# A change to a kernel

A Trainium2 kernel in raw Bass. Each change is traced through the code before it is run; then its result is given, and at the end why.

## The inputs

From the reference program:

~~~python
D_MODEL = 1024
BATCH = 1
SEQ = 512
DEPTH = 1
DEC_BATCH = 1
DEC_SEQ = 32
PAST_LEN = 512
CHUNK = 64
GLA_HEADS = 4
GLA_DV = D_MODEL // 2 // GLA_HEADS
GLA_DK = GLA_DV // 2
GLA_GATE_RANK = 16
GLA_TAU = 16.0
GLA_WIDTH = GLA_HEADS * GLA_DV
SWA_HEAD_DIM = 64
SWA_Q_HEADS = D_MODEL // 2 // SWA_HEAD_DIM
SWA_KV_HEADS = 2
SWA_GROUP = SWA_Q_HEADS // SWA_KV_HEADS
SWA_WIDTH = SWA_Q_HEADS * SWA_HEAD_DIM
WINDOW = 128
WINDOW_CHUNKS = WINDOW // CHUNK
MIX_WIDTH = GLA_WIDTH + SWA_WIDTH
N_GROUPS = 4
EXPERTS_PER_GROUP = 8
EXPERT_FF = 256
TOP_K_INNER = 2
DEEPNORM_ALPHA = (2.0 * DEPTH) ** 0.25
DEEPNORM_BETA = (8.0 * DEPTH) ** -0.25
LN_EPS = 1e-5
NEG_INF = -1e30
IN_SPLITS = (GLA_HEADS * GLA_DK, GLA_HEADS * GLA_DK, GLA_WIDTH, GLA_WIDTH, GLA_GATE_RANK,
             SWA_WIDTH, SWA_KV_HEADS * SWA_HEAD_DIM, SWA_KV_HEADS * SWA_HEAD_DIM)
IN_WIDTH = sum(IN_SPLITS)
kernel_name = "hymba_gla_swa_sink_hmoe_deepnorm_adaln_stream_step"
~~~

The reference program's inputs, by name, type and shape:

~~~text
x_prompt: float32 [1, 512, 1024]
x_sample: float32 [1, 32, 1024]
c_prompt: float32 [1, 1024]
c_sample: float32 [1, 1024]
state_gla: float32 [1, 1, 4, 64, 128]
cache_swa_k: float32 [1, 1, 128, 2, 64]
cache_swa_v: float32 [1, 1, 128, 2, 64]
ada_w: float32 [1, 1024, 6144]
ada_b: float32 [1, 6144]
w_in: float32 [1, 1024, 2320]
gla_a2_w: float32 [1, 16, 256]
gla_a2_b: float32 [1, 256]
gla_norm_w: float32 [1, 128]
swa_sinks: float32 [1, 8]
w_o: float32 [1, 1024, 1024]
ln1_g: float32 [1, 1024]
ln1_b: float32 [1, 1024]
router_g_w: float32 [1, 1024, 4]
router_g_b: float32 [1, 4]
router_e_w: float32 [1, 4, 1024, 8]
router_e_b: float32 [1, 4, 8]
moe_w_gate: float32 [1, 4, 8, 1024, 256]
moe_w_up: float32 [1, 4, 8, 1024, 256]
moe_w_down: float32 [1, 4, 8, 256, 1024]
ln2_g: float32 [1, 1024]
ln2_b: float32 [1, 1024]
~~~

## The kernel

This version passes the check below. Parts that the changes do not touch are left out, as marked.

~~~python
import concourse.bass as bass
from concourse import mybir
from contextlib import ExitStack
def hymba_stream_step(nc, x_prompt, x_sample, c_prompt, c_sample, state_gla, cache_swa_k, cache_swa_v,
                      ada_w, ada_b, w_in, gla_a2_w, gla_a2_b, gla_norm_w, swa_sinks, w_o, ln1_g, ln1_b,
                      router_g_w, router_g_b, router_e_w, router_e_b, moe_w_gate, moe_w_up, moe_w_down,
                      ln2_g, ln2_b,
                      y_prompt, y_sample, state_prompt, k_prompt, v_prompt, state_sample, k_sample, v_sample):
    f32, i32, bf16 = mybir.dt.float32, mybir.dt.int32, mybir.dt.bfloat16
    f32r = mybir.dt.float32r
    ALU = mybir.AluOpType
    ACT = mybir.ActivationFunctionType
    AX = mybir.AxisListType
    P = 128
    D = x_prompt.shape[2]
    KD = D // P
    LP, LS = x_prompt.shape[1], x_sample.shape[1]
    T = LP + LS
    NP = LP // P
    NT = NP + 1
    ROWS = [P] * NP + [LS]
    CH = 64
    NCH = LP // CH
    H, DK, DV = state_gla.shape[2:]
    HD = cache_swa_k.shape[4]
    NQ = swa_sinks.shape[1]
    WIN = cache_swa_k.shape[2]
    KW = WIN + P
    NG, NE = router_g_w.shape[2], router_e_w.shape[3]
    E = NG * NE
    FF = moe_w_gate.shape[4]
    NF = FF // P
    ALPHA = 2.0 ** 0.25
    EPS = 1e-5
    O_GQ, O_GK, O_GV, O_GR, O_GA = 0, H * DK, 2 * H * DK, 2 * H * DK + H * DV, 2 * H * DK + 2 * H * DV
    RANK = gla_a2_w.shape[1]
    O_SQ = O_GA + RANK
    O_SK = O_SQ + NQ * HD
    O_SV = O_SK + 2 * HD
    UC = 256
    C = 64
    PAIRS = 2 * T
    NOV = PAIRS // (C + 1)
    OVT = (T - 1) // C
    NBLK = E + NOV
    EMPTY = 4096
    R = 5
    HALF = D // 2
    mod_d = nc.dram_tensor("mod_scratch", [2, 6 * D], f32).ap()
    h2_d = nc.dram_tensor("h2_scratch", [2 * T, HALF], f32).ap()
    acc_d = nc.dram_tensor("sum_rows", [2 * T, HALF], f32).ap()
    def cols(w, c, n):
        return w[:, c:c + n].rearrange("(k p) n -> p k n", p=P)
    NR = 6
# ... lines 55 to 57 left out
    NA = 6 * D // UC
    LEAD = [0, 2, 1, 3]
    for p in LEAD:
        units += [("ada", 2 * p), ("ada", 2 * p + 1)]
    WIN_UNITS = ["gq", "gk", "sq0", "sq1", "kv", "gv0", "gv1", "gr0", "gr1"]
# ... lines 63 to 74 left out
    with ctx:
        def sb(name, shape, dt=f32):
            return ctx.enter_context(nc.sbuf_tensor(name, shape, dt))
        def sem(name):
            return ctx.enter_context(nc.semaphore(name))
        bank = [ctx.enter_context(nc.psum_tensor(f"bank{i}", [P, 512], f32)) for i in range(8)]
        def place_r(name, shape):
            with nc.sbuf_tensor(name, shape, f32r) as t:
                return t
# ... lines 84 to 94 left out
        S = sb("S", [P, NCH + 3, 2, DV])
# ... lines 96 to 104 left out
        shsc = sb("shsc", [P, 4 * KD])
        wga = sb("wga", [P, KD, RANK])
        a2w = sb("a2w", [RANK, H * DK])
        a2b = sb("a2b", [P, H * DK])
# ... lines 109 to 118 left out
        before = sb("before", [P, P])
# ... lines 120 to 145 left out
        def early_sb(name, shape):
            return early.enter_context(nc.sbuf_tensor(name, shape, f32))
        hL = place_r("h_low", [P, KD, T])
        areaA = early_sb("areaA", [P, KD, T])
        hT, mixT = areaA, areaA
        areaB = early_sb("areaB", [P, 8 * T * 2])
        GW = 2 * T
        def area_b(i, n=1):
            return areaB[:, i * GW:(i + n) * GW]
# ... lines 155 to 159 left out
        gv = areaC[:, 0:NT * H * DV].rearrange("p (j n) -> p j n", j=NT)
        wga_r = areaC_r[:, 9 * D:9 * D + 2 * KD * RANK].rearrange("p (i k n) -> p i k n", i=2, k=KD)
        wH = [ring_r[:, NR - 1, :], S_r[:, 2 * DV:2 * DV + KD * UC]]
        gt2st = areaC[0:98, 7 * D:7 * D + UC]
        grg = areaC[:, NT * 512:2 * NT * 512].rearrange("p (j n) -> p j n", j=NT)
        PT = areaC[:, 7 * D:9 * D].rearrange("p (h b q) -> p h b q", h=NQ, b=2)
# ... lines 166 to 197 left out
        pe_c, c_ex, cs_ready = sem("c_transposed"), sem("c_exp"), sem("cs_ready")
        pe_xt, xt_ev = sem("x_transposed"), sem("xT_evacuated")
        ada_ev, pe_sc, h_ready = sem("mod_evacuated"), sem("mod_transposed"), sem("h_ready")
        pe_t, t_ev = sem("proj_T_done"), sem("proj_T_evacuated")
# ... lines 202 to 234 left out
        sc_ready = sem("scale_shift_ready")
        h_high, h_low, ga_high = sem("h_high_parts"), sem("h_low_parts"), sem("ga_high")
        iw_h, iw_l = sem("proj_weights_high"), sem("proj_weights_low")
        s_gt1, s_gt2 = sem("gt1_rows"), sem("gt2_rows")
        block = ctx.enter_context(nc.Block())
        def tok(j):
            return slice(P * j, P * j + ROWS[j])
        def shift_of(k, b):
            return shsc[:, 2 * k + b:2 * k + b + 1]
        def scale_of(k, b):
            return shsc[:, 2 * (KD + k) + b:2 * (KD + k) + b + 1]
        def place(n):
            return n % NR1 if n < N0 else n % NR
        def slot(n):
            return ring[:, place(n), :]
# ... lines 250 to 264 left out
        NDMA = [len(unit_src(*u)) for u in units]
        def full_count(n):
            return sum(16 * NDMA[m] for m in range(n % NR1, n + 1, NR1))
# ... lines 268 to 271 left out
        SLOT_W = 3 * KD * UC
        def wslot(k):
            if k < 2:
                return ring[:, 3 * k:3 * k + 3, :].rearrange("p r n -> p (r n)")
            return late_w[:, (k - 2) * SLOT_W:(k - 1) * SLOT_W]
        def piece(k, r):
            return wslot(k)[:, r * KD * UC:(r + 1) * KD * UC]
        def expert_src(e, r):
            w = W3[r][0].rearrange("g e a b -> (g e) a b")
            w = w[e] if isinstance(e, int) else w[bass.ds(e, 1)].rearrange("o a b -> (o a) b")
            if r < 2:
                return w.rearrange("(h p k) n -> p h k n", h=2, p=P)
            return w.rearrange("(f p) n -> p f n", p=P)
        def slot_view(n, kd):
            return slot(n).rearrange("p (k n) -> p k n", k=kd)
        LAST = {"gq": (pe_t, 3), "gk": (pe_t, 5), "sq0": (pe_t, 7), "sq1": (pe_t, 9), "kv": (pe_tok, NT),
                "gv0": (pe_tok, 2 * NT), "gv1": (pe_tok, 3 * NT), "gr0": (pe_tok, 4 * NT), "gr1": (pe_tok, 5 * NT)}
        def turn_of(p):
            return LEAD.index(p) if p < len(LEAD) else p
        def freed(n):
            kind, u = units[n]
            if kind == "ada":
                return pe_mod, turn_of(u // 2) + 1
            if kind == "wo":
                return (wo_used, u + 1) if u < KD // 2 - 1 else (pe_y, NT)
            return LAST[kind]
        NPAIR1, NPAIR2, NPAIR = NA1 // 2, NA2 // 2, NA // 2
        ADA_STATE = {0: NPAIR1, 1: NPAIR1 + 1, 2: NPAIR1 + 2}
        ADA_GLA = {0: NPAIR1 + 3, 2: NPAIR1 + 4, 4: NPAIR1 + 5}
        assert ADA_GLA[4] == NPAIR2 - 1 and NPAIR - NPAIR2 == 2
        TOK = [(kind, j) for kind in ("kv", "gv0", "gv1", "gr0", "gr1") for j in range(NT)]
        def t_cut(tb):
            return LP if tb == 9 else T // 2
        SPLIT_AT = {-1: 6, 1: 7, 2: 8}
        places = [(j, f) for j in range(NT + 1) for f in range(4) if (j, f) not in ((0, 2), (0, 3), (NT, 0), (NT, 1))]
        TOK_AT = dict(zip(places, range(NT, len(TOK))))
        def at(base, step, i):
            return base if i is None else i * step + base
# ... lines 310 to 339 left out
            def load(e, k, r):
                dst = piece(k, r).rearrange("p (h k n) -> p h k n", h=2, k=4) if r < 2 else piece(k, r).rearrange("p (f n) -> p f n", f=NF)
                sp.dma_start(dst, expert_src(e, r)).then_inc(w_gu[k] if r < 2 else w_dn[k], 16)
# ... lines 343 to 382 left out
        NCONST, NSLOT = 24, 30
# ... lines 384 to 386 left out
            def link(ins):
                chain[0] += 1
                ins.then_inc(pl, 1)
                pool.wait_ge(pl, chain[0])
# ... lines 391 to 418 left out
                          allow_small_or_imprecise_dtypes=True))
            link(pool.iota(iof[:, :], pattern=[[1, C]], base=0, channel_multiplier=0, allow_small_or_imprecise_dtypes=True))
            link(pool.iota(thr[:, :], pattern=[[C, OVT]], base=C, channel_multiplier=0, allow_small_or_imprecise_dtypes=True))
            link(pool.memset(halfc[0:C, :], float(2 * EMPTY)))
            link(pool.memset(halfc[C:P, :], float(2 * EMPTY + 1)))
            link(pool.tensor_copy(before_b[:, :], before[:, :]))
            link(pool.memset(ones_b[:, :], 1.0))
            pool.wait_ge(tok_ev, NT)
            pool.dma_start(k_prompt[0, 0].rearrange("t h d -> t (h d)"), skt[:, 0, :]).then_inc(s_kv, 16)
            pool.dma_start(v_prompt[0, 0].rearrange("t h d -> t (h d)"), svt[:, NP - 1, :]).then_inc(s_kv, 16)
            for dst, old, new in ((k_sample, kc[LS:P, :], skt[0:LS, 1, :]), (v_sample, svt[LS:P, NP, :], svt[0:LS, NP + 1, :])):
                d = dst[0, 0].rearrange("t h d -> t (h d)")
                pool.dma_start(d[0:WIN - LS, :], old).then_inc(s_kv, 16)
                pool.dma_start(d[WIN - LS:WIN, :], new).then_inc(s_kv, 16)
            pool.wait_ge(pe_pv, NT)
            pool.memset(At[:, :, :, :], 0.0).then_inc(at_zero, 1)
            pool.wait_ge(s_ev, 4 * NT)
            pool.dma_start(ln2[:, 0, :], ln2_g.to_broadcast([P, D])).then_inc(s_ln2, 16)
            pool.dma_start(ln2[:, 1, :], ln2_b.to_broadcast([P, D])).then_inc(s_ln2, 16)
            pool.wait_ge(u_ev, NT)
            for dst, n in ((state_prompt, NCH), (state_sample, NCH + 2)):
                pool.dma_start(dst[0, 0].rearrange("(a h) k v -> (h k) a v", a=2), S[:, n, :, :]).then_inc(s_kv, 16)
            pool.wait_ge(s_kv, 16 * 8)
            def mod_rows(a, loaded):
                c = slice((a + 2) * D, (a + 3) * D)
                pool.dma_start(modP[a], mod_d[0:1, c].to_broadcast([P, D])).then_inc(loaded, 16)
                pool.dma_start(modS[a][0:LS, :], mod_d[1:2, c].to_broadcast([LS, D])).then_inc(loaded, 16)
            def store_mod(c, n, staged):
                for t in range(4):
                    dst = mod_d[:, c * D:(c + n) * D].rearrange("b (p t c) -> b p t c", t=4, c=P)[:, :, t, :]
                    pool.dma_start(dst, staged[32 * t:32 * t + 2, :].rearrange("b (p c) -> b p c", c=P)).then_inc(s_mod, 16)
            pool.wait_ge(ada_ev, NPAIR1 + 2)
            store_mod(2, 1, modst[:, 4 * P:6 * P])
            pool.wait_ge(s_mod, 64)
            mod_rows(0, s_gt1)
            pool.wait_ge(ada_ev, NPAIR2)
            store_mod(3, 2, modst[:, 6 * P:10 * P])
            pool.wait_ge(s_mod, 128)
            pool.wait_ge(pe_o, NT)
            mod_rows(1, s_modb)
            mod_rows(2, s_modb)
            pool.wait_ge(og_ready, NT)
            pool.dma_start(ln1[:, 0, :], ln1_g.to_broadcast([P, D])).then_inc(s_ln1, 16)
            pool.dma_start(ln1[:, 1, :], ln1_b.to_broadcast([P, D])).then_inc(s_ln1, 16)
            pool.wait_ge(gt2_ev, NPAIR - NPAIR2)
            store_mod(5, 1, gt2st)
            pool.wait_ge(pe_y, NT)
            pool.wait_ge(pe_rt, NT)
            pool.wait_ge(h2_st[0], 16 * ((NT + 1) // 2))
            pool.wait_ge(h2_st[1], 16 * (NT // 2))
            link(pool.memset(xg[:, :, :], 0.0))
            pool.wait_ge(s_mod, 192)
            for b in range(2):
                for h in range(2):
                    c = 5 * D + h * HALF
                    pool.dma_start(gtw[h * C:(h + 1) * C, b, :], mod_d[b:b + 1, c:c + HALF].to_broadcast([C, HALF])).then_inc(s_gt2, 16)
            pool.wait_ge(tbl_ready, 1)
            def gather(b, a):
                pool.indirect_dma_start(
                    out=xg[:, a, :], out_offset=None, in_=h2_d[:, :],
                    in_offset=bass.IndirectOffsetOnAxis(ap=srci[:, b:b + 1], axis=0),
                    bounds_check=2 * T - 1, oob_is_err=False).then_inc(s_g[a], 16)
            def scatter(b, a):
                pool.wait_ge(y_ev2, b + 1)
                if b == 0:
                    pool.wait_ge(s_acc, 16 * NT)
                else:
                    pool.wait_ge(s_sc[1 - a], 16 * ((b + 1) // 2))
                pool.indirect_dma_start(
                    out=acc_d[:, :], out_offset=bass.IndirectOffsetOnAxis(ap=srci[:, b:b + 1], axis=0),
                    in_=ye[:, a, :], in_offset=None,
                    bounds_check=2 * T - 1, oob_is_err=False, compute_op=ALU.add).then_inc(s_sc[a], 16)
            gather(0, 0)
            gather(1, 1)
            pool.wait_ge(ov_ready, 1)
            pairs = pool.value_load(ovi[0:1, 0:1], min_val=0, max_val=NOV // 2)
            for e in range(E + 2):
                if e < E:
                    pool.wait_ge(pe_xe, e + 1)
                    gather(e + 2, e % 2)
                if e >= 2:
                    scatter(e - 2, e % 2)
            for i in range(NOV // 2):
                with pool.If(pairs > i):
                    for b in (E + 2 * i, E + 2 * i + 1):
                        if b + 2 < NBLK:
                            pool.wait_ge(pe_xe, b + 1)
                            gather(b + 2, b % 2)
                    for b in (E + 2 * i, E + 2 * i + 1):
                        scatter(b, b % 2)
            for a in range(2):
                pool.wait_ge(s_g[a], 16 * (E // 2) + 16)
        @block.scalar
        def _(act):
            chain = [0]
            def link(ins):
                chain[0] += 1
                ins.then_inc(ac, 1)
                act.wait_ge(ac, chain[0])
            act.wait_ge(pl, NCONST)
            act.wait_ge(pe_c, 1)
            act.activation(cx[:, :], bank[0][:, 0:2 * KD], ACT.Exp, scale=-1.0).then_inc(c_ex, 1)
            act.dma_start(wga[:, :, :], cols(w_in[0], O_GA, RANK)).then_inc(s_misc, 16)
            act.dma_start(a2w[:, :], gla_a2_w[0]).then_inc(s_misc, 16)
            act.dma_start(a2b[:, :], gla_a2_b.to_broadcast([P, H * DK])).then_inc(s_misc, 16)
            act.dma_start(nw[:, :], gla_norm_w.to_broadcast([P, DV])).then_inc(s_misc, 16)
            act.dma_start(sinks[:, :], swa_sinks.to_broadcast([P, NQ])).then_inc(s_misc, 16)
            act.dma_start(kc[:, :], cache_swa_k[0, 0].rearrange("t h d -> t (h d)")).then_inc(s_kc, 16)
            act.dma_start(svt[:, NP, :], cache_swa_v[0, 0].rearrange("t h d -> t (h d)")).then_inc(s_misc, 16)
            act.dma_start(S[:, NCH + 1, :, :], state_gla[0, 0].rearrange("(a h) k v -> (h k) a v", a=2)).then_inc(s_misc, 16)
            for q in range(2 * NT):
                j, half = q // 2, q % 2
                act.wait_ge(pe_xt, q + 1)
                r = ROWS[j]
                act.activation(hT[:, 4 * half:4 * half + 4, tok(j)],
                               bank[1 + q % 2][:, 0:4 * r].rearrange("p (k t) -> p k t", k=4), ACT.Copy).then_inc(xt_ev, 1)
            dests = [gaT] + [gq[:, 0], gq[:, 1], gk[:, 0], gk[:, 1]] + [sqT[:, i] for i in range(4)] + [skT]
            def evac_t(tb):
                act.wait_ge(pe_t, tb + 1)
                d = dests[tb]
                m = RANK if tb == 0 else P
                s = DK ** -0.5 if tb in (1, 2) else 1.0
                c = t_cut(tb)
                off = c + (WIN if tb == 9 else 0)
                act.activation(d[0:m, 0:c], bank[1 + tb % 2][0:m, 0:c], ACT.Copy, scale=s).then_inc(t_ev, 1)
                act.activation(d[0:m, off:off + T - c], bank[5 + tb % 2][0:m, 0:T - c], ACT.Copy, scale=s).then_inc(t_ev, 1)
            act.wait_ge(s_misc, 16 * 7)
            act.activation(wga_r[:, 0, :, :], wga[:, :, :], ACT.Copy).then_inc(ga_high, 1)
            for k in range(KD):
                act.wait_ge(sc_ready, k // 4 + 1)
                act.activation(hH[:, k, 0:LP], hT[:, k, 0:LP], ACT.Identity, scale=scale_of(k, 0), bias=shift_of(k, 0))
                act.activation(hH[:, k, LP:T], hT[:, k, LP:T], ACT.Identity, scale=scale_of(k, 1), bias=shift_of(k, 1)).then_inc(h_high, 1)
            def high_unit(q):
                n = NA1 + q
                act.wait_ge(full[place(n)], full_count(n))
                if q >= 2:
                    act.wait_ge(*freed(n - 2))
                act.activation(wH[q % 2], slot(n), ACT.Copy).then_inc(iw_h, 1)
            high_unit(0)
            high_unit(1)
            for tb in range(3):
                evac_t(tb)
            high_unit(2)
            evac_t(3)
            act.wait_ge(z_abs, 1)
            link(act.activation(zt, zt, ACT.Exp, scale=-1.0))
            act.activation(zt, zt, ACT.Ln, bias=1.0).then_inc(z_ln, 1)
            evac_t(4)
            high_unit(3)
            evac_t(5)
            evac_t(6)
            high_unit(4)
            act.wait_ge(b_ready, 2)
            act.activation(eb, bc, ACT.Exp).then_inc(e_ready, 1)
            act.activation(ebn, bc, ACT.Exp, scale=-1.0).then_inc(e_ready, 1)
            act.activation(ed, ed, ACT.Exp).then_inc(e_ready, 1)
            evac_t(7)
            evac_t(8)
            high_unit(5)
            evac_t(9)
            act.wait_ge(pe_t, 11)
            act.activation(skT[:, LP:LP + WIN], bank[1][:, 0:WIN], ACT.Copy).then_inc(t_ev, 1)
            def win(j):
                return (P, KW) if j == 0 else (0, KW) if j < NP else (0, WIN + LS)
            def probs(j):
                r = ROWS[j]
                lo, hi = win(j)
                act.wait_ge(m_ready, j + 1)
                c = 16 + 32 * (j % 2)
                for h in range(NQ):
                    sc = Ssc[j % 2][0:r, h, 0:hi - lo]
                    act.activation(sc, sc, ACT.Exp, bias=small[0:r, c + 8 + h:c + 9 + h],
                                   accum_out=small[0:r, c + 16 + h:c + 17 + h]).then_inc(p_exp, 1)
                act.activation(small[0:r, c + 24:c + 32], small[0:r, c + 24:c + 32], ACT.Exp).then_inc(p_exp, 1)
            def evac_pt(j):
                r = ROWS[j]
                nb = 1 if j == 0 else 2
                for f in range(4):
                    act.wait_ge(pe_pt, 4 * j + f + 1)
                    if f == 0:
                        act.wait_ge(pe_pv, j)
                    src = bank[5 + f % 2][:, 0:2 * nb * r].rearrange("p (h b q) -> p h b q", h=2, b=nb)
                    if j < NP:
                        act.activation(PT[:, 2 * f:2 * f + 2, 0:nb, 0:r], src, ACT.Copy).then_inc(pt_ev, 1)
                    else:
                        link(act.activation(PT[:, 2 * f:2 * f + 2, 0, 0:r], src[:, :, 0, :], ACT.Copy))
                        act.activation(PT[0:LS, 2 * f:2 * f + 2, 1, 0:r], src[0:LS, :, 1, :], ACT.Copy).then_inc(pt_ev, 1)
            def evac_pv(j):
                act.wait_ge(pe_pv, j + 1)
                act.activation(mixS[:, :, tok(j)], bank[7][:, 0:4 * ROWS[j]].rearrange("p (k t) -> p k t", k=4),
                               ACT.Copy).then_inc(pv_ev, 1)
            high_unit(SPLIT_AT[-1])
            for j in range(NT + 1):
                if j >= 1:
                    evac_pt(j - 1)
                if j < NT:
                    probs(j)
                if j >= 1:
                    evac_pv(j - 1)
                if j in SPLIT_AT:
                    high_unit(SPLIT_AT[j])
            for j in range(NT):
                act.wait_ge(pe_kd, j + 1)
                if j >= 2:
                    act.wait_ge(pe_u, j - 1)
                act.activation(kdT[0:ROWS[j], j % 2, :], bank[0][0:ROWS[j], 0:2 * P], ACT.Copy).then_inc(kd_ev, 1)
            def mix_stats(j):
                r = ROWS[j]
                act.wait_ge(pe_o, j + 1)
                if j >= 2:
                    act.wait_ge(og_ready, j - 1)
                o4 = osb[0:r, j % 2, :].rearrange("p (a b v) -> p a b v", a=2, b=2)
                for par in range(2):
                    act.activation(o4[:, :, par, :], bank[3 + par][0:r, 0:2 * DV].rearrange("p (a v) -> p a v", a=2),
                                   ACT.Copy).then_inc(o_ev, 1)
                act.wait_ge(o_ev, 2 * (j + 1))
                for h in range(H):
                    link(act.activation(gex[0:r, j % 2, h * DV:(h + 1) * DV], osb[0:r, j % 2, h * DV:(h + 1) * DV], ACT.Square,
                                        accum_out=small[0:r, 8 * (j % 2) + h:8 * (j % 2) + h + 1]))
                ss = small[0:r, 8 * (j % 2):8 * (j % 2) + H]
                link(act.activation(ss, ss, ACT.Ln, scale=1.0 / DV, bias=epst[0:r, 0:1]))
                link(act.activation(ss, ss, ACT.Exp, scale=-0.5))
                act.wait_ge(tok_ev, 25)
                act.activation(gex[0:r, j % 2, :], grg[0:r, j, :], ACT.Exp, scale=-1.0).then_inc(o_sq, 1)
            def evac_og(j):
                act.wait_ge(pe_og, j + 1)
                act.activation(mixT[:, 0:4, tok(j)], bank[5][:, 0:4 * ROWS[j]].rearrange("p (k t) -> p k t", k=4),
                               ACT.Copy).then_inc(mg_ev, 1)
            for j in range(NT + 3):
                if j >= 3:
                    evac_og(j - 3)
                if 1 <= j <= NT:
                    mix_stats(j - 1)
            def rstd(j):
                act.wait_ge(v_ready, j + 1)
                v = stat[0:ROWS[j], j % 2, 13:14]
                link(act.activation(v, v, ACT.Ln, bias=epst[0:ROWS[j], 0:1]))
                act.activation(v, v, ACT.Exp, scale=-0.5).then_inc(v_ln, 1)
            def evac_h2(j):
                r = ROWS[j]
                act.wait_ge(h2_ready, j + 1)
                act.dma_start(h2_d.rearrange("(t h) n -> t (h n)", h=2)[P * j:P * j + r, :], h2[0:r, j % 2, :]).then_inc(h2_st[j % 2], 16)
                for half in range(2):
                    act.wait_ge(pe_ht, 2 * j + half + 1)
                    if half == 0:
                        act.wait_ge(pe_rt, j)
                    act.activation(h2Tt[:, 4 * half:4 * half + 4, 0:r],
                                   bank[5 + half][:, 0:4 * r].rearrange("p (k t) -> p k t", k=4), ACT.Copy).then_inc(ht_ev, 1)
            def evac_gt2(i):
                act.wait_ge(pe_mod, NPAIR2 + i + 1)
                act.activation(gt2st[:, i * P:(i + 1) * P], bank[3 + i % 2][0:98, 0:P], ACT.Copy).then_inc(gt2_ev, 1)
            def scale_x(j):
                r = ROWS[j]
                x = x_tok[0:r, j, :]
                act.activation(x, x, ACT.Copy, scale=ALPHA).then_inc(x_al, 1)
                act.wait_ge(x_al, j + 1)
                act.dma_start(acc_d.rearrange("(t h) n -> t (h n)", h=2)[P * j:P * j + r, :], x).then_inc(s_acc, 16)
            for j in range(NT + 1):
                if j >= 1:
                    evac_h2(j - 1)
                if j < NT:
# ... lines 680 to 687 left out
            def silu(a, w, used):
                act.wait_ge(*used)
                act.activation(sgl[:, a, :], bank[2 + a][:, 0:P], ACT.Silu).then_inc(sg_done, 1)
            def evac_hT(a, w):
                act.wait_ge(pe_hT, w)
                act.activation(hT2[:, a, :], bank[4][:, 0:P], ACT.Copy).then_inc(hT_ev, 1)
# ... lines 694 to 714 left out
        def _(pe):
# ... lines 716 to 721 left out
            def wait_unit(n):
                pe.wait_ge(full[place(n)], full_count(n))
# ... lines 724 to 740 left out
            for q in range(2 * NT):
                j, half = q // 2, q % 2
                r = ROWS[j]
                if q >= 2:
                    pe.wait_ge(xt_ev, q - 1)
                for k in range(4):
                    kk = 4 * half + k
# ... lines 748 to 758 left out
            PARTS = ((0, 0), (0, 1), (1, 0))
            hHL = (hH, hL)
            def unit_parts(q):
                return wH[q % 2].rearrange("p (k n) -> p k n", k=KD), ring_r[:, place(NA1 + q), :].rearrange("p (k n) -> p k n", k=KD)
            def proj_t(tb, w, cs):
# ... lines 764 to 766 left out
                for bk, ts in ((1, slice(0, t_cut(tb))), (5, slice(t_cut(tb), T))):
                    for ph, pw in PARTS:
                        for k in range(KD):
                            if tb == 0 and bk == 1:
                                if ph + pw == 0:
                                    pe.wait_ge(h_high, k + 1)
                                elif pw == 1:
                                    pe.wait_ge(h_low, 1)
                                else:
                                    pe.wait_ge(h_low, k + 2)
                            mm = pe.matmul(bank[bk + tb % 2][0:m, 0:ts.stop - ts.start], w[pw][:, k, cs], hHL[ph][:, k, ts],
                                           start=(ph + pw == 0 and k == 0), stop=(ph == 1 and k == KD - 1))
                return mm
            pe.wait_ge(s_misc, 16 * 7)
            proj_t(0, (wga_r[:, 0, :, :], wga_r[:, 1, :, :]), slice(0, RANK)).then_inc(pe_t, 1)
            tb = 1
            for q, kind in enumerate(("gq", "gk")):
# ... lines 784 to 826 left out
            def fill(j, f):
                if (j, f) in TOK_AT:
                    proj_tok(TOK_AT[(j, f)])
# ... lines 830 to 844 left out
            def key_blocks(j):
                return [(0, P)] if j == 0 else [(0, P), (P, P)] if j < NP else [(0, P), (P, LS)]
            def pt(j, fs):
                r = ROWS[j]
                pe.wait_ge(p_ready, j + 1)
                nb = len(key_blocks(j))
                for f in fs:
                    if 4 * j + f >= 2:
                        pe.wait_ge(pt_ev, 4 * j + f - 1)
                    for h in range(2):
                        for b, (kb, kn) in enumerate(key_blocks(j)):
                            c = (h * nb + b) * r
                            mm = pe.transpose(bank[5 + f % 2][0:kn, c:c + r], Ssc[j % 2][0:r, 2 * f + h, kb:kb + kn], ident[0:r, 0:r])
                    mm.then_inc(pe_pt, 1)
            def pv(j):
                r = ROWS[j]
                pe.wait_ge(pt_ev, 4 * (j + 1))
                if j >= 1:
                    pe.wait_ge(pv_ev, j)
                tiles = [0] if j == 0 else [j - 1, j] if j < NP else [NP, NP + 1]
                for i in range(4):
                    for g in range(2):
                        for b, (kb, kn) in enumerate(key_blocks(j)):
                            mm = pe.matmul(bank[7][g * HD:(g + 1) * HD, i * r:(i + 1) * r], svt[0:kn, tiles[b], g * HD:(g + 1) * HD],
                                           PT[0:kn, 4 * g + i, b, 0:r], start=(b == 0), stop=(b == len(tiles) - 1))
                mm.then_inc(pe_pv, 1)
# ... lines 871 to 913 left out
            def gla_scores(j):
                r = ROWS[j]
                if j >= 1:
                    pe.wait_ge(a_ev, j)
                for par in range(2):
                    q0 = par * DK
                    for a in range(2):
                        for up in range(2):
                            ks, qs = (ebn, eb) if up == 0 else (bc, gq)
                            mm = pe.matmul(bank[1 + par][0:r, (2 * up + a) * P:(2 * up + a) * P + r],
                                           ks[q0:q0 + DK, a, tok(j)], qs[q0:q0 + DK, a, tok(j)], start=True, stop=True)
                mm.then_inc(pe_a, 1)
# ... lines 926 to 944 left out
            def gla_turn(j):
                r = ROWS[j]
                pe.wait_ge(og_ready, j + 1)
                if j >= 1:
                    pe.wait_ge(mg_ev, j)
                for k in range(4):
                    mm = pe.transpose(bank[5][:, k * r:(k + 1) * r], og[0:r, k * P:(k + 1) * P], ident[0:r, 0:r])
                mm.then_inc(pe_og, 1)
# ... lines 953 to 999 left out
                pe.wait_ge(ht_ev, 2 * (j + 1))
                if j >= 1:
                    pe.wait_ge(rt_ev, j)
                for k in range(KD):
                    mm = pe.matmul(bank[7][0:r, 0:NG + E], h2Tt[:, k, 0:r], rw[:, k, :], start=(k == 0), stop=(k == KD - 1))
                mm.then_inc(pe_rt, 1)
            pe.wait_ge(s_misc2, 16 * (NG + 3))
            for j in range(1, NT):
                out_proj(j)
                if j == 1:
                    pe.wait_ge(mg_ev, NT)
                route(j - 1)
            pe.wait_ge(y_ev, 2 * (NT - 1))
            ada(NPAIR2, 3)
            route(NT - 1)
            ada(NPAIR2 + 1, 4)
            pe.wait_ge(oh_ready, 1)
            pe.wait_ge(pl, NSLOT)
            ranks = bank[0][:, 0:NT * E].rearrange("p (j e) -> p j e", j=NT)
            pe.matmul(bank[0][:, 0:NT * E], before_b[:, :], picks[:, :, :].rearrange("p j e -> p (j e)"), start=True, stop=False)
            for i in range(NT - 1):
                mm = pe.matmul(ranks[:, i + 1:NT, :], ones_b[:, :], picks[:, i:i + 1, :].broadcast_to([P, NT - 1 - i, E]),
                               start=False, stop=(i == NT - 2))
            for i in range(NT):
                mm = pe.matmul(bank[1][0:E, 0:1], picks[0:ROWS[i], i, :], ones_b[0:ROWS[i], 0:1], start=(i == 0), stop=(i == NT - 1))
            mm.then_inc(pe_rank, 1)
            pe.wait_ge(extra_ready, 1)
            pe.matmul(bank[2][:, 0:E + 1], extra[:, 0:1].to_broadcast([E, P]), before[0:E, 0:E + 1],
                      start=True, stop=True).then_inc(pe_start, 1)
            pe.wait_ge(hot_ready, 1)
            for k in range(2):
                for j in range(NT):
                    i = k * NT + j
                    for half in range(2):
                        mm = pe.matmul(bank[7][half * C:(half + 1) * C, 0:NBLK], rank_hot[0:ROWS[j], i, :], block_hot[0:ROWS[j], i, :],
                                       start=(i == 0), stop=(i == 2 * NT - 1))
            mm.then_inc(pe_tbl, 1)
            pe.wait_ge(hotw_ready, 1)
            for kind, js in enumerate((range(NP), range(NP, NT))):
                for half in range(2):
                    todo = [(k, j) for k in range(2) for j in js]
                    for k, j in todo:
                        mm = pe.matmul(bank[5 + kind][half * C:(half + 1) * C, 0:NBLK], rank_hot[0:ROWS[j], k * NT + j, :],
                                       weight_hot[0:ROWS[j], k * NT + j, :], start=((k, j) == todo[0]), stop=((k, j) == todo[-1]))
            mm.then_inc(pe_wtb, 1)
            def turn_x(a, gw, free):
                pe.wait_ge(s_g[a], gw)
                if free is not None:
                    pe.wait_ge(xe_ev, free)
                for k in range(4):
                    mm = pe.transpose(bank[a][:, k * P:(k + 1) * P],
                                      xg[:, a, :].rearrange("p (n k) -> p k n", k=4)[:, k, :], ident[:, :])
                mm.then_inc(pe_xe, 1)
            def gate_up(a, k, loaded, rows, hid_free):
                pe.wait_ge(w_gu[k], loaded)
                pe.wait_ge(xe_ev, rows)
                if hid_free is not None:
                    pe.wait_ge(hid_done, hid_free)
                w = wslot(k)[:, 0:2 * KD * UC].rearrange("p (g k f n) -> p k f g n", g=2, k=KD, f=2)
                for kk in range(KD):
                    h = kk // 4
                    x = xT[:, a, kk % 4, h * C:(h + 1) * C]
                    for f in range(2):
                        mm = pe.matmul(bank[2 + a][f * C:(f + 1) * C, 0:2 * P], x, w[:, kk, f, :, :],
                                       start=(kk == 0), stop=(kk == KD - 1))
                mm.then_inc(pe_gu[k], 1)
            def turn_h(a, ready, free):
                pe.wait_ge(hid_done, ready)
                if free is not None:
                    pe.wait_ge(hT_ev, free)
                pe.transpose(bank[4][:, 0:P], hid[:, a, :], ident[:, :]).then_inc(pe_hT, 1)
            def down(a, k, loaded, turned, free):
                pe.wait_ge(w_dn[k], loaded)
                pe.wait_ge(hT_ev, turned)
                if free is not None:
                    pe.wait_ge(y_ev2, free)
                w = piece(k, 2).rearrange("p (f n) -> p f n", f=NF)
                for f in range(NF):
                    for c in range(2):
                        mm = pe.matmul(bank[5 + a][c * C:(c + 1) * C, :], hT2[:, a, f * C:(f + 1) * C],
                                       w[:, f, c * HALF:(c + 1) * HALF], start=(f == 0), stop=(f == NF - 1))
                mm.then_inc(pe_dn[k], 1)
            pe.wait_ge(tbl_ready, 1)
            pe.wait_ge(wsl_ready, 2)
            turn_x(0, 16, None)
            for e in range(E + 1):
                if e < E:
                    gate_up(e % 2, e % R, 32 * (e // R + 1), e + 1, e - 1 if e >= 2 else None)
                if e >= 1:
                    turn_h((e - 1) % 2, e, e - 1 if e >= 2 else None)
                if e + 1 < E:
                    turn_x((e + 1) % 2, 16 * ((e + 1) // 2 + 1), e if e >= 1 else None)
                if e >= 1:
                    b = e - 1
                    down(b % 2, b % R, 16 * (b // R + 1), b + 1, b - 1 if b >= 2 else None)
            pe.wait_ge(ov_ready, 1)
            pairs = pe.value_load(ovi[0:1, 0:1], min_val=0, max_val=NOV // 2)
            for i in range(NOV // 2):
                with pe.If(pairs > i):
                    for b in (E + 2 * i, E + 2 * i + 1):
                        turn_x(b % 2, 16 * (b // 2 + 1), b - 1)
                    for b in (E + 2 * i, E + 2 * i + 1):
                        gate_up(b % 2, b % R, 32 * (b // R + 1), b + 1, b - 1)
                    for b in (E + 2 * i, E + 2 * i + 1):
                        turn_h(b % 2, b + 1, b)
                        down(b % 2, b % R, 16 * (b // R + 1), b + 1, b - 1)
        @block.vector
        def _(dve):
            chain = [0]
            def link(ins):
                chain[0] += 1
                ins.then_inc(dv, 1)
                dve.wait_ge(dv, chain[0])
            def bcast(ap, shape):
                return ap.broadcast_to(shape)
            dve.wait_ge(pl, NCONST)
            link(dve.scalar_tensor_tensor(dist[:, :], dist[:, :], -1.0, dist[:, :], ALU.mult, ALU.max))
            link(dve.memset(dist[0:CH, WIN + CH:KW], 1e32))
            link(dve.memset(dist[CH:P, 0:CH], 1e32))
            for h in range(NQ):
                dve.tensor_scalar(biasH[:, h, :], dist[:, :], -(2.0 ** (-(8.0 / NQ) * (h + 1))), None, ALU.mult)
            dve.wait_ge(c_ex, 1)
            link(dve.tensor_scalar(cx[:, :], cx[:, :], 1.0, None, ALU.add))
            link(dve.reciprocal(cx[:, :], cx[:, :]))
            dve.tensor_tensor(csT[:, :], bank[0][:, 0:2 * KD], cx[:, :], ALU.mult).then_inc(cs_ready, 1)
            def mod_evac(p, bk):
                dve.wait_ge(pe_mod, turn_of(p) + 1)
                for t in range(4):
                    ev = dve.tensor_copy(modst[32 * t:32 * t + 2, p * P:(p + 1) * P], bank[bk][32 * t:32 * t + 2, 0:P])
                ev.then_inc(ada_ev, 1)
            dve.wait_ge(ga_high, 1)
            dve.tensor_tensor(wga_r[:, 1, :, :], wga[:, :, :], wga_r[:, 0, :, :].bitcast(f32), ALU.subtract).then_inc(h_low, 1)
            for i in range(2):
                mod_evac(LEAD[2 * i], 3)
                mod_evac(LEAD[2 * i + 1], 4)
                dve.wait_ge(pe_sc, i + 1)
                link(dve.tensor_copy(shsc[:, KD * i:KD * (i + 1)], bank[0][:, 32 + 8 * i:40 + 8 * i]))
                dve.tensor_scalar(shsc[:, 2 * KD + KD * i:2 * KD + KD * (i + 1)], bank[0][:, 48 + 8 * i:56 + 8 * i], 1.0, None,
                                  ALU.add).then_inc(sc_ready, 1)
                dve.wait_ge(sc_ready, i + 1)
                dve.wait_ge(xt_ev, 2 * NT)
                for k in range(4 * i, 4 * i + 4):
                    dve.wait_ge(h_high, k + 1)
                    for b, cs in ((0, slice(0, LP)), (1, slice(LP, T))):
                        dve.tensor_scalar(hT[:, k, cs], hT[:, k, cs], scale_of(k, b), shift_of(k, b), ALU.mult, ALU.add).then_inc(h_ready, 1)
                    dve.wait_ge(h_ready, 2 * (k + 1))
                    dve.tensor_tensor(hL[:, k, :], hT[:, k, :], hH[:, k, :].bitcast(f32), ALU.subtract).then_inc(h_low, 1)
            def low_unit(q):
                dve.wait_ge(iw_h, q + 1)
                dve.tensor_tensor(ring_r[:, place(NA1 + q), :], slot(NA1 + q), wH[q % 2].bitcast(f32), ALU.subtract).then_inc(iw_l, 1)
            low_unit(0)
            low_unit(1)
            dve.wait_ge(s_misc, 16 * 7)
            for j in range(NT):
                r = ROWS[j]
                dve.wait_ge(pe_z, j + 1)
                dve.tensor_tensor(z[0:r, j, :], bank[7 if j % 2 == 0 else 0][0:r, 0:H * DK], a2b[0:r, :], ALU.add).then_inc(z_ev, 1)
            low_unit(2)
            dve.wait_ge(z_ev, NT)
            dve.scalar_tensor_tensor(zt, z, -1.0, z, ALU.mult, ALU.max).then_inc(z_abs, 1)
            dve.wait_ge(z_ln, 1)
            dve.scalar_tensor_tensor(z, z, 0.0, zt, ALU.min, ALU.subtract).then_inc(l_ready, 1)
            for j in range(NT):
                r = ROWS[j]
                dve.wait_ge(pe_z, NT + j + 1)
                dve.tensor_copy(bc[:, :, tok(j)], bank[7 if j % 2 == 0 else 0][:, 0:2 * r].rearrange("p (a t) -> p a t", a=2)).then_inc(z_ev, 1)
            low_unit(3)
            dve.wait_ge(z_ev, 2 * NT)
            for a in range(2):
                bp = bc[:, a, 0:LP].rearrange("p (n t) -> p n t", t=CH)
                link(dve.tensor_tensor(ed[:, a, 0:LP].rearrange("p (n t) -> p n t", t=CH),
                                       bcast(bp[:, :, CH - 1:CH], [P, NCH, CH]), bp, ALU.subtract))
                dve.tensor_tensor(ed[:, a, LP:T], bcast(bc[:, a, T - 1:T], [P, LS]), bc[:, a, LP:T], ALU.subtract).then_inc(b_ready, 1)
            low_unit(4)
            dve.wait_ge(e_ready, 3)
            dve.wait_ge(t_ev, 10)
            for a in range(2):
                dve.tensor_copy(gend[:, a, 0:NCH], eb[:, a, 0:LP].rearrange("p (n t) -> p n t", t=CH)[:, :, CH - 1])
                link(dve.tensor_copy(gend[:, a, NCH:NCH + 1], eb[:, a, T - 1:T]))
            link(dve.tensor_tensor(bc, gk, eb, ALU.mult))
            link(dve.tensor_tensor(eb, gq, eb, ALU.mult))
            link(dve.tensor_tensor(gq, gq, ebn, ALU.mult))
            link(dve.tensor_tensor(ebn, gk, ebn, ALU.mult))
            dve.tensor_tensor(ed, gk, ed, ALU.mult).then_inc(gla_ready, 1)
            def evac_tok(m):
                kind, j = TOK[m]
                r = ROWS[j]
                dve.wait_ge(pe_tok, m + 1)
                src = bank[3 + m % 2]
                if kind == "kv":
                    i = NP + 1 if j == NP else j
                    if j >= NP - 1:
                        link(dve.tensor_copy(skt[0:r, j - NP + 1, :], src[0:r, 0:2 * HD]))
                        dve.tensor_copy(svt[0:r, i, :], src[0:r, 2 * HD:4 * HD]).then_inc(tok_ev, 1)
                    else:
                        dve.tensor_copy(svt[0:r, i, :], src[0:r, 0:2 * HD]).then_inc(tok_ev, 1)
                else:
                    dst = gv if kind in ("gv0", "gv1") else grg
                    c = UC * int(kind[-1])
                    dve.tensor_copy(dst[0:r, j, c:c + UC], src[0:r, 0:UC]).then_inc(tok_ev, 1)
            def fill(j, f):
                if (j, f) in TOK_AT:
                    evac_tok(TOK_AT[(j, f)])
            low_unit(5)
            for m in range(NT):
                evac_tok(m)
            def stats_of(j):
                return (small[0:ROWS[j], 16 + 32 * (j % 2) + 8 * i:24 + 32 * (j % 2) + 8 * i] for i in range(4))
            def key_window(j):
                return (P, KW) if j == 0 else (0, KW) if j < NP else (0, WIN + LS)
            def scores(j, g):
                r = ROWS[j]
                w0, w1 = key_window(j)
                n = w1 - w0
                sc = Ssc[j % 2]
                if j >= 2 and g == 0:
                    dve.wait_ge(pe_pt, 4 * (j - 1))
                for par in range(2):
                    dve.wait_ge(pe_qk, 4 * j + 2 * g + par + 1)
                    h0 = 4 * par + 2 * g
                    dve.scalar_tensor_tensor(sc[0:r, h0:h0 + 2, 0:n],
                                             bank[1 + par][0:r, :].rearrange("p (a n) -> p a n", a=2)[:, :, 0:n],
                                             HD ** -0.5, biasH[0:r, h0:h0 + 2, w0:w1], ALU.mult, ALU.add).then_inc(s_ev, 1)
            def maxima(j):
                r = ROWS[j]
                w0, w1 = key_window(j)
                dve.wait_ge(s_ev, 4 * (j + 1))
                mx, nm, rsum, es = stats_of(j)
                link(dve.tensor_reduce(mx, Ssc[j % 2][0:r, :, 0:w1 - w0], AX.X, ALU.max))
                link(dve.tensor_tensor(mx, mx, sinks[0:r, :], ALU.max))
                link(dve.tensor_tensor(es, sinks[0:r, :], mx, ALU.subtract))
                dve.tensor_scalar(nm, mx, -1.0, None, ALU.mult).then_inc(m_ready, 1)
            def normalise(j):
                r = ROWS[j]
                n = P if j == 0 else KW if j < NP else WIN + LS
                mx, nm, rsum, es = stats_of(j)
                sc = Ssc[j % 2][0:r, :, 0:n]
                dve.wait_ge(p_exp, (NQ + 1) * (j + 1))
                link(dve.tensor_tensor(rsum, rsum, es, ALU.add))
                link(dve.reciprocal(rsum, rsum))
                dve.tensor_tensor(sc, sc, bcast(rsum.unsqueeze(2), [r, NQ, n]), ALU.mult).then_inc(p_ready, 1)
            low_unit(SPLIT_AT[-1])
            for j in range(NT + 1):
                if j < NT:
                    scores(j, 0)
                fill(j, 0)
                if j < NT:
                    scores(j, 1)
                if j >= 1:
                    normalise(j - 1)
                fill(j, 1)
                if j < NT:
                    maxima(j)
                fill(j, 2)
                fill(j, 3)
                if j in SPLIT_AT:
                    low_unit(SPLIT_AT[j])
            for j in range(NT):
                if j in ADA_STATE:
                    mod_evac(ADA_STATE[j], 3 + ADA_STATE[j] % 2)
                dve.wait_ge(pe_u, j + 1)
                for c in range(2 if j < NP else 1):
                    n = 2 * j + c
                    s0, s1 = (n, n + 1) if j < NP else (NCH + 1, NCH + 2)
                    for a in range(2):
                        last = dve.scalar_tensor_tensor(S[:, s1, a, :], S[:, s0, a, :], gend[:, a, n:n + 1],
                                                        bank[6 + c][:, a * DV:(a + 1) * DV], ALU.mult, ALU.add)
                        if a == 0 or c == 0 and j < NP:
                            link(last)
                        else:
                            last.then_inc(u_ev, 1)
# ... lines 1271 to 1309 left out
            def ln_stats(x, j, done):
                r = ROWS[j]
                st = stat[0:r, j % 2, :]
                link(dve.bn_stats(st[:, 0:6], x[:, 0:512]))
                link(dve.bn_stats(st[:, 6:12], x[:, 512:D]))
                dve.bn_aggr(st[:, 12:14], st[:, 0:12]).then_inc(done, 1)
            def ln_finish(x, j, rows):
                r = ROWS[j]
                st = stat[0:r, j % 2, :]
                link(dve.tensor_scalar(x, x, st[:, 12:13], st[:, 13:14], ALU.subtract, ALU.mult))
                link(dve.tensor_tensor(x, x, rows[0:r, 0, :], ALU.mult))
            def logits(j):
                r = ROWS[j]
                dve.wait_ge(pe_rt, j + 1)
                dve.tensor_tensor(lg[0:r, j, :], bank[7][0:r, 0:NG + E], rb[0:r, :], ALU.add).then_inc(rt_ev, 1)
            def residual(j):
                r = ROWS[j]
                md = modP if j < NP else modS
                x = x_tok[0:r, j, :]
                dve.wait_ge(pe_y, j + 1)
                for half in range(2):
                    c = slice(512 * half, 512 * (half + 1))
                    dve.tensor_tensor(ytmp[0:r, c], bank[1 + 2 * (j % 2) + half][0:r, :], md[0][0:r, c], ALU.mult).then_inc(y_ev, 1)
                dve.wait_ge(y_ev, 2 * (j + 1))
                link(dve.scalar_tensor_tensor(x, x, ALPHA, ytmp[0:r, :], ALU.mult, ALU.add))
                ln_stats(x, j, v_ready)
# ... lines 1336 to 1358 left out
            def q5(i):
                return rt[:, i, :].rearrange("p (j e) -> p j e", j=NT)
            def q4(i):
                return rt[:, i, 0:NT * NG].rearrange("p (j e) -> p j e", j=NT)
            def over(i, shape):
                return bcast(rs[:, i, :].unsqueeze(2), shape)
            def first_max(v, mxi, eq, out, n, shape):
                link(dve.tensor_tensor(eq, v, over(mxi, shape), ALU.is_equal))
                link(dve.tensor_tensor(eq, eq, bcast(iow[:, 0:n].unsqueeze(1), shape), ALU.mult))
                link(dve.tensor_reduce(rs[:, 9, :], eq, AX.X, ALU.max))
                link(dve.tensor_tensor(out, eq, over(9, shape), ALU.is_equal))
            dve.wait_ge(rt_ev, NT)
            link(dve.tensor_reduce(rs[:, 0, :], g, AX.X, ALU.max))
            link(dve.tensor_tensor(q4(0), g, over(0, R4), ALU.subtract))
            first_max(g, 0, q4(1), q4(2), NG, R4)
            link(dve.tensor_scalar(q4(2), q4(2), 1e30, -1e30, ALU.mult, ALU.add))
# ... lines 1375 to 1381 left out
            dve.tensor_tensor(picks[:, :, :], q5(4), q5(5), ALU.add).then_inc(oh_ready, 1)
            dve.tensor_tensor(rs[:, 5, :], rs[:, 4, :], rs[:, 3, :], ALU.subtract).then_inc(r_ex0, 1)
            dve.wait_ge(pl, NSLOT)
            I2 = 2 * NT
# ... lines 1386 to 1388 left out
            def pick(i):
                return pk[:, i, :]
            def wide(i, n):
                return bcast(pick(i).unsqueeze(2), [P, I2, n])
            def tile_over(ap, n):
                return bcast(ap.unsqueeze(1), [P, I2, n])
# ... lines 1395 to 1410 left out
            link(dve.scalar_tensor_tensor(pick(4), pick(4), float(E - 1), pick(2), ALU.add, ALU.add))
            link(dve.tensor_tensor(pick(4), pick(4), pick(0), ALU.subtract))
            link(dve.scalar_tensor_tensor(pick(4), pick(2), 1.0, pick(4), ALU.is_ge, ALU.mult))
            link(dve.tensor_tensor(pick(4), pick(4), pick(0), ALU.add))
# ... lines 1415 to 1440 left out
            def evac_x(a, turned, free):
                dve.wait_ge(pe_xe, turned)
                if free is not None:
                    dve.wait_ge(*free)
                dve.tensor_copy(xT[:, a, :, :], bank[a][:, :].rearrange("p (k n) -> p k n", k=4)).then_inc(xe_ev, 1)
            def hidden(a, ready, free):
                dve.wait_ge(sg_done, ready)
                if free is not None:
                    dve.wait_ge(pe_hT, free)
                dve.tensor_tensor(hid[:, a, :], bank[2 + a][:, P:2 * P], sgl[:, a, :], ALU.mult).then_inc(hid_done, 1)
            def gated_rows(b, free):
                a = b % 2
                dve.wait_ge(pe_dn[b % R], b // R + 1)
                if free is not None:
                    dve.wait_ge(s_sc[a], free)
                if b >= 1:
                    dve.wait_ge(y_ev2, b)
                y = bank[5 + a][:, :]
                dve.scalar_tensor_tensor(yt[:, :], y, wsl[:, 0, b:b + 1], gtw[:, 0, :], ALU.mult, ALU.mult).then_inc(y_part, 1)
                dve.scalar_tensor_tensor(ye[:, a, :], y, wsl[:, 1, b:b + 1], gtw[:, 1, :], ALU.mult, ALU.mult).then_inc(y_part, 1)
                dve.wait_ge(y_part, 2 * (b + 1))
                dve.tensor_tensor(ye[:, a, :], ye[:, a, :], yt[:, :], ALU.add).then_inc(y_ev2, 1)
            def gate_up_done(b):
                return pe_gu[b % R], b // R + 1
# ... lines 1465 to 1486 left out
            def spread(j):
                x = x_tok[0:ROWS[j], j, :]
                st = stat[0:ROWS[j], j % 2, :]
                dve.wait_ge(s_fin[j], 16)
                link(dve.bn_stats(st[:, 0:6], x[:, 0:512]))
                link(dve.bn_stats(st[:, 6:12], x[:, 512:D]))
                link(dve.bn_aggr(st[:, 12:14], st[:, 0:12]))
                link(dve.tensor_scalar(st[:, 13:14], st[:, 13:14], EPS, None, ALU.add))
                dve.reciprocal(st[:, 13:14], st[:, 13:14]).then_inc(f_v, 1)
            def normalised(j):
                x = x_tok[0:ROWS[j], j, :]
                st = stat[0:ROWS[j], j % 2, :]
                link(dve.scalar_tensor_tensor(x, x, st[:, 12:13], ln2[0:ROWS[j], 0, :], ALU.subtract, ALU.mult))
                dve.wait_ge(f_l, j + 1)
                dve.scalar_tensor_tensor(x, x, st[:, 13:14], ln2[0:ROWS[j], 1, :], ALU.mult, ALU.add).then_inc(f_o, 1)
# ... lines 1502 to 1508 left out
_INS = ["x_prompt", "x_sample", "c_prompt", "c_sample", "state_gla", "cache_swa_k", "cache_swa_v",
# ... lines 1510 to 1512 left out
_OUTS = [(1, 512, 1024), (1, 32, 1024), (1, 1, 4, 64, 128), (1, 1, 128, 2, 64), (1, 1, 128, 2, 64),
         (1, 1, 4, 64, 128), (1, 1, 128, 2, 64), (1, 1, 128, 2, 64)]
def kernel(**inputs):
# ... lines 1516 to 1521 left out
    for name in _INS:
        a = _np.ascontiguousarray(inputs[name])
        arrays[f"in_{name}_dram"] = a
        args.append(nc.dram_tensor(f"in_{name}_dram", a.shape, _mybir.dt.from_np(a.dtype), kind="ExternalInput").ap())
    for i, shape in enumerate(_OUTS):
        args.append(nc.dram_tensor(f"out_{i}_dram", shape, _mybir.dt.float32, kind="ExternalOutput").ap())
# ... lines 1528 to 1531 left out
~~~

## The check

Each version is built for the chip and then run in the instruction-level simulator with its race detector on. The run must end, and the outputs must be finite and agree with the reference within bounds. A version can fail by a data race, a semaphore race, a deadlock, NaN or inf, wrong values, a read of memory that it has not written, or a refusal by the build. The simulator fills memory that was never written with NaN and refuses most reads of bytes that still belong to an earlier tile.

## Change 1, to the kernel above

~~~diff
--- before.py
+++ after.py
@@ -546,6 +546,7 @@
             act.activation(wga_r[:, 0, :, :], wga[:, :, :], ACT.Copy).then_inc(ga_high, 1)
             for k in range(KD):
                 act.wait_ge(sc_ready, k // 4 + 1)
+                act.wait_ge(xt_ev, 2 * NT)
                 act.activation(hH[:, k, 0:LP], hT[:, k, 0:LP], ACT.Identity, scale=scale_of(k, 0), bias=shift_of(k, 0))
                 act.activation(hH[:, k, LP:T], hT[:, k, LP:T], ACT.Identity, scale=scale_of(k, 1), bias=shift_of(k, 1)).then_inc(h_high, 1)
             def high_unit(q):
@@ -1127,8 +1128,6 @@
                 for t in range(4):
                     ev = dve.tensor_copy(modst[32 * t:32 * t + 2, p * P:(p + 1) * P], bank[bk][32 * t:32 * t + 2, 0:P])
                 ev.then_inc(ada_ev, 1)
-            dve.wait_ge(ga_high, 1)
-            dve.tensor_tensor(wga_r[:, 1, :, :], wga[:, :, :], wga_r[:, 0, :, :].bitcast(f32), ALU.subtract).then_inc(h_low, 1)
             for i in range(2):
                 mod_evac(LEAD[2 * i], 3)
                 mod_evac(LEAD[2 * i + 1], 4)
@@ -1137,6 +1136,9 @@
                 dve.tensor_scalar(shsc[:, 2 * KD + KD * i:2 * KD + KD * (i + 1)], bank[0][:, 48 + 8 * i:56 + 8 * i], 1.0, None,
                                   ALU.add).then_inc(sc_ready, 1)
                 dve.wait_ge(sc_ready, i + 1)
+                if i == 0:
+                    dve.wait_ge(ga_high, 1)
+                    dve.tensor_tensor(wga_r[:, 1, :, :], wga[:, :, :], wga_r[:, 0, :, :].bitcast(f32), ALU.subtract).then_inc(h_low, 1)
                 dve.wait_ge(xt_ev, 2 * NT)
                 for k in range(4 * i, 4 * i + 4):
                     dve.wait_ge(h_high, k + 1)
~~~

### Trace

1. The hunks.
- Hunk 1 (ScalarE): adds `act.wait_ge(xt_ev, 2 * NT)` in the `k` loop, ahead of the two Identity activations that read `hT` and write `hH`. NT = 5, so the value is 10.
- Hunk 2 (VectorE): removes `dve.wait_ge(ga_high, 1)` and the `tensor_tensor` that writes `wga_r[:, 1]` and increments `h_low`, from ahead of the `for i in range(2)` loop.
- Hunk 3 (VectorE): puts the same two lines inside that loop for `i == 0`, after `dve.wait_ge(sc_ready, i + 1)` and before `dve.wait_ge(xt_ev, 2 * NT)`.

2. Hunk 1: can the new wait be met? `xt_ev` is incremented by ScalarE's own ten copies, q = 0..9, each `.then_inc(xt_ev, 1)`, all issued earlier in the same stream. Each depends on `pe_xt` ≥ q+1, and PE's transposes depend on `xt_ev` ≥ q−1 only in the printed lines. The final value is 10, which needs all ten increments, so no other set of increments meets it. For k = 0, 4 and 7 the value is the same; after k = 0 the wait is already met. ScalarE had to issue those ten copies before reaching this point anyway, so the wait adds only completion of the `hT` writes before the `hT` reads.

3. Hunks 2 and 3: is there a cycle from the delay? The new VectorE order is `mod_evac(0, 3)` (`pe_mod` ≥ 1), `mod_evac(2, 4)` (`pe_mod` ≥ 2), `pe_sc` ≥ 1, the `shsc` writes, `sc_ready` ≥ 1, `ga_high` ≥ 1, the subtract. The `ga_high` increment comes from `act.activation(wga_r[:, 0, :, :], wga[:, :, :], ACT.Copy)`, which needs `s_misc` ≥ 112 and the ten `pe_xt` waits, and precedes ScalarE's `sc_ready` wait. In the passing version all of these came about with no VectorE `mod_evac` issued, since VectorE stood at the `ga_high` wait first. So `ga_high` does not depend on anything VectorE does in the loop and still arrives.

4. Does anything ahead of the new position need `h_low` ≥ 1? The printed waiters are in `proj_t(0)`: `pe.wait_ge(h_low, 1)` for part (0,1). PE reaches it only after part (0,0), which waits `h_high` ≥ 1..8. `h_high` = 8 needs `sc_ready` ≥ 2, which VectorE gives in trip i = 1, after the subtract is issued in trip i = 0. `pe_sc` ≥ 2 must therefore come before `proj_t(0)` in PE's stream, and so do the `pe_mod` increments for the lead pairs. Nothing PE does before that waits on `h_low` in the printed lines; `ada` and the `pe_sc` lines are left out and are not guessed at.

5. The `h_low` count. Increments in VectorE issue order: the `wga_r` subtract (1), then `hL[:, k]` for k = 0 (2), k = 3 (5), k = 4 (6), k = 7 (9). The `if i == 0` guard keeps it to one `wga_r` increment. PE's waits of 1 and k+2 = 2..9 match as before.

6. Could `hL[:, 0]` increment before the subtract, so that value 1 is met by a different increment? Before the move, waits such as `sc_ready` lay between them. Now between them lie `xt_ev` ≥ 10, `h_high` ≥ 1, two `tensor_scalar` on `hT`, and `dve.wait_ge(h_ready, 2)`. The Trainium skill, PSUM page, states the VectorE queue is strict FIFO and that an increment attached to an engine instruction fires at completion. The `h_ready` wait is met by two instructions queued behind the subtract, and `hL[:, 0]` is issued after that wait. This is the same arrangement that separates `hL[:, k]` from `hL[:, k+1]`. Also, by step 4 PE is at its `h_low` ≥ 1 wait only after `h_high` = 8, that is after `sc_ready` = 2, an increment VectorE issues behind the subtract.

7. Operands of the moved instruction. `wga_r[:, 0]` is written by ScalarE and ordered by `ga_high`, which moved along. `wga` is written by DMA, ordered through ScalarE's `s_misc` ≥ 112 ahead of that copy. The output `wga_r[:, 1]` lies in `areaC_r` at columns 9·1024 + 128 = 9344 to 9472. Other printed users of areaC: `gv` 0..2560, `grg` 2560..5120, `gt2st` 7168..7424, `PT` 7168..9216; none overlaps. Lines 155 to 159 and 166 to 197 are left out. Operands, dtype and partitions are unchanged.

8. Neighbours. Before it: the `tensor_scalar` into `shsc`, closed by the `sc_ready` wait, and with different memory. After it: `tensor_scalar` on `hT` with `shsc` scalars, no shared bytes. Waits lost from the old position: `ga_high` no longer precedes the first two `mod_evac` calls and the `shsc` writes. These read bank 3, bank 4 and bank 0 and write `modst`, `shsc`. What `ga_high` implied was ScalarE's reads of banks 1 and 2, its bank 0 read (covered by `c_ex` ≥ 1, still waited earlier) and the `s_misc` loads, which these instructions do not read. ScalarE's `shsc` reads follow `sc_ready`. The later `a2b` read has its own `dve.wait_ge(s_misc, 16 * 7)`.

9. Weighing. No cycle, counts unchanged, no lost order on printed buffers. The riskiest access is the moved read of `wga_r[:, 0]` and `wga`, closed by `dve.wait_ge(ga_high, 1)`; next is the `h_low` order, closed by `dve.wait_ge(h_ready, 2 * (k + 1))`. The forecast is a pass.

Verdict before the run: it passes the check (chance of passing: 90 in 100).

### Result

The version passed the check. It also gave the right result on a Trainium2 chip.

## Why change 1 passed

A near version failed with a data race:

~~~text
RaceCondition: Single-core race (core 0)
READ(areaA) without proper synchronization with prior op WRITE(areaA) which is Activation instruction #18, but this READ is only synchronized with Activation instructions through #17.
Prior Instruction I-1307 : ACT Activation wait:S[x_transposed]>=9 out=[dt.float32@areaA_set+512:[[4352, 128], [544, 4], [1, 32]]] in=[dt.float32@bank1_set:[[512, 128], [1, 128]], 0, 1, 0] func=ActivationFunctionType.Copy  update:S[xT_evacuated]++1
[cut]
~~~

From that version to this one:

~~~diff
--- before.py
+++ after.py
@@ -547,4 +547,5 @@
             for k in range(KD):
                 act.wait_ge(sc_ready, k // 4 + 1)
+                act.wait_ge(xt_ev, 2 * NT)
                 act.activation(hH[:, k, 0:LP], hT[:, k, 0:LP], ACT.Identity, scale=scale_of(k, 0), bias=shift_of(k, 0))
                 act.activation(hH[:, k, LP:T], hT[:, k, LP:T], ACT.Identity, scale=scale_of(k, 1), bias=shift_of(k, 1)).then_inc(h_high, 1)
~~~

The weak place is ScalarE's Identity activations reading `hT`, which is `areaA`, after ScalarE's own ten copies wrote it. Before the change the order went through VectorE: the `wga_r[:, 0]` copy, queued behind those copies, incremented `ga_high`; VectorE waited on it before incrementing `sc_ready`; ScalarE waited on `sc_ready`. Moving `dve.wait_ge(ga_high, 1)` behind the first `sc_ready` increment cuts that chain for k = 0..3. `act.wait_ge(xt_ev, 2 * NT)` restores the order: 10 needs all ten copies complete.

The near version lacks only that line. I-1307 waits `x_transposed>=9`, so q = 8, j = 4, half = 0: offset 512, 4 × 32 elements, `hT[:, 0:4, 512:544]`. The message cuts the reader; it is likely the k = 0 activation on `hT[:, k, LP:T]`, since VectorE waits for 10 itself. The bound #17 fits `pe.wait_ge(xt_ev, q - 1)` at q = 9, which covers copies 0..7.

The rule fits the message: a read needs a semaphore path from the write, even on one engine, where an explicit drain between the two serves too. The Trainium skill, VectorE page, says AWS's compiler treats a same-engine read-after-write likewise; it does not measure this ScalarE pair. The near version on a chip: not run.

The trace in hindsight. The verdict was right, but the main risk was misplaced. Step 2 came closest: the wait gives "completion of the `hT` writes before the `hT` reads", yet it was not tied to the removed wait. Step 8 lists what "`ga_high` implied" and omits ScalarE's ten `hT` writes, relayed back through `sc_ready`. Step 9, "no lost order on printed buffers", holds for the whole change only because `act.wait_ge(xt_ev, 2 * NT)` replaces the order that the move lost, which the step does not say. Step 9's "riskiest access is the moved read" is false: it is ScalarE's read of `hT`. The counts 10, 112, 2..9 and 9344 to 9472 hold. Steps 4 and 7 rested on left-out lines; the pass settles both: no deadlock, no race reported.

To carry over. When a wait moves behind an increment on the same engine, list every read and write the wait covered and every waiter of that increment, including the engine that made those reads and writes. Here `ga_high` then `sc_ready` ordered ScalarE's writes of `hT` before its own reads.
